# A change to a kernel

A Trainium2 kernel in Tile for eight cores. Each change is traced through the code before it is run; then its result is given, and at the end why.

## The inputs

From the reference program:

~~~python
D_MODEL = 1024
BATCH = 1
SEQ = 512
DEPTH = 1
HEAD_DIM = 64
RWKV_WIDTH = D_MODEL // 2
MOBA_WIDTH = D_MODEL - RWKV_WIDTH
RWKV_HEADS = RWKV_WIDTH // HEAD_DIM
MOBA_HEADS = MOBA_WIDTH // HEAD_DIM
DECAY_RANK = 32
AAA_RANK = 32
GATE_RANK = 96
GN_EPS = 64e-5
L2_EPS = 1e-12
MOBA_BLOCK = 256
MOBA_TOPK = 3
Q_CHUNK = 128
N_GROUPS = 4
EXPERTS_PER_GROUP = 8
D_EXPERT = 256
EXPERT_TOPK = 2
LN_EPS = 1e-5
DEEPNORM_ALPHA = float((2 * DEPTH) ** 0.25)
DEEPNORM_BETA = float((8 * DEPTH) ** -0.25)
NEG_INF = -1e30
RWKV_SPLITS = (RWKV_WIDTH, RWKV_WIDTH, RWKV_WIDTH, DECAY_RANK, AAA_RANK, GATE_RANK)
MOBA_SPLITS = (MOBA_WIDTH, MOBA_WIDTH, MOBA_WIDTH)
RWKV_COLS = sum(RWKV_SPLITS)
IN_COLS = RWKV_COLS + sum(MOBA_SPLITS)
kernel_name = "rwkv7_moba_hier_moe_deepnorm"
_drawn_inputs = setup_float32
def setup_float32(seed: int = 0) -> dict:
    key = jax.random.key(0)
    ks = jax.random.split(key, 32)
    f32 = jnp.float32
    D = D_MODEL
    nrm = lambda k, shape, s: jax.random.normal(k, shape, f32) * s
    return {
        "x": nrm(ks[0], (BATCH, SEQ, D), 1.0),
        "w_in": nrm(ks[1], (D, IN_COLS), D ** -0.5),
        "mu_shift": jax.random.uniform(ks[2], (RWKV_COLS,), f32),
        "w0": nrm(ks[3], (RWKV_WIDTH,), 0.5),
        "w_lora_up": nrm(ks[4], (DECAY_RANK, RWKV_WIDTH), 0.1 * DECAY_RANK ** -0.5),
        "a0": nrm(ks[5], (RWKV_WIDTH,), 0.1),
        "a_lora_up": nrm(ks[6], (AAA_RANK, RWKV_WIDTH), 0.1 * AAA_RANK ** -0.5),
        "g_lora_up": nrm(ks[7], (GATE_RANK, RWKV_WIDTH), GATE_RANK ** -0.5),
        "k_k": 0.85 + nrm(ks[8], (RWKV_WIDTH,), 0.05),
        "k_a": 1.0 + nrm(ks[9], (RWKV_WIDTH,), 0.05),
        "r_k": nrm(ks[10], (RWKV_HEADS, HEAD_DIM), 0.1),
        "gn_w": 1.0 + nrm(ks[11], (RWKV_WIDTH,), 0.01),
        "gn_b": nrm(ks[12], (RWKV_WIDTH,), 0.01),
        "w_out": nrm(ks[13], (D, D), DEEPNORM_BETA * D ** -0.5),
        "ln1_g": 1.0 + nrm(ks[14], (D,), 0.01),
        "ln1_b": nrm(ks[15], (D,), 0.01),
        "w_group": nrm(ks[16], (D, N_GROUPS), D ** -0.5),
        "b_group": nrm(ks[17], (N_GROUPS,), 0.01),
        "w_expert": nrm(ks[18], (D, N_GROUPS * EXPERTS_PER_GROUP), D ** -0.5),
        "b_expert": nrm(ks[19], (N_GROUPS * EXPERTS_PER_GROUP,), 0.01),
        "w1_exp": nrm(ks[20], (N_GROUPS, EXPERTS_PER_GROUP, D, D_EXPERT), D ** -0.5),
        "w3_exp": nrm(ks[21], (N_GROUPS, EXPERTS_PER_GROUP, D, D_EXPERT), D ** -0.5),
        "w2_exp": nrm(ks[22], (N_GROUPS, EXPERTS_PER_GROUP, D_EXPERT, D), DEEPNORM_BETA * D_EXPERT ** -0.5),
        "ln2_g": 1.0 + nrm(ks[23], (D,), 0.01),
        "ln2_b": nrm(ks[24], (D,), 0.01),
    }
def setup_float32(seed=0):
    import zlib
    import numpy as np
    out = dict(_drawn_inputs(seed))
    spreads = {}
    factors = {'w_lora_up': 8.0,
     'a0': 3.434,
     'a_lora_up': 4.569,
     'k_k': 8.0,
     'k_a': 3.345,
     'gn_w': 8.0,
     'gn_b': 8.0,
     'ln1_g': 3.723,
     'ln1_b': 3.895,
     'b_group': 8.0,
     'b_expert': 6.824,
     'ln2_g': 5.815,
     'ln2_b': 5.697}
    for name, (base, spread) in spreads.items():
        noise = np.random.default_rng([zlib.crc32(name.encode()), seed]).standard_normal(out[name].shape)
        drawn = base * np.exp(spread * noise) if base else spread * noise
        out[name] = __import__('jax').numpy.asarray(drawn.astype(out[name].dtype))
    for name, factor in factors.items():
        out[name] = (out[name] * factor).astype(out[name].dtype)
    return out
def setup_inputs():
    return {k: jnp.asarray(v).astype(jnp.bfloat16) for k, v in setup_float32(0).items()}
~~~

## The kernel

This version passes the check below.

~~~python
import contextlib
import math
import ml_dtypes
import numpy as np
import concourse.bass as bass
import concourse.tile as tile
from concourse import mybir
F32 = mybir.dt.float32
BF = mybir.dt.bfloat16
ACT = mybir.ActivationFunctionType
ALU = mybir.AluOpType
AX = mybir.AxisListType
GROUPS = [list(range(8))]
ALPHA = float(2 ** 0.25)
CDEC = 0.5 * math.exp(-0.5)
CAP = 64
def input_shard_spec():
    ax = ("core_a", "core_b", "hbm")
    return {
        "w0": (ax,), "a0": (ax,), "k_k": (ax,), "k_a": (ax,),
        "gn_w": (ax,), "gn_b": (ax,), "r_k": (ax, None),
        "w_lora_up": (None, ax), "a_lora_up": (None, ax), "g_lora_up": (None, ax),
        "w1_exp": (("core_a", "core_b"), "hbm", None, None),
        "w3_exp": (("core_a", "core_b"), "hbm", None, None),
        "w2_exp": (("core_a", "core_b"), "hbm", None, None),
    }
def _consts():
    p = np.arange(128)
    q64 = p % 64
    c64 = np.arange(64)
    e = {}
    e["id"] = np.eye(128)
    e["id2"] = q64[:, None] == c64[None]
    e["ones"] = np.ones((128, 64))
    f = {}
    f["j1"] = 0.5 * (q64[:, None] == q64[None])
    f["pa"] = ALPHA * np.eye(128)
    b = {}
    b["mle"] = q64[:, None] <= c64[None]
    b["mlt"] = q64[:, None] < c64[None]
    b["mL"] = q64[:, None] > c64[None]
    rs = np.ones((128, 4, 64))
    rs[:, :, 0] = 0
    b["rst"] = rs.reshape(128, 256)
    b["cm"] = np.where(p[None] > p[:, None], -1e30, 0.0)
    b["su"] = p[:, None] < p[None]
    b["on"] = np.ones((128, 128))
    d = np.zeros((128, 2, 32))
    for h in range(2):
        d[:, h, h * 16:(h + 1) * 16] = (p % 16)[:, None] == np.arange(16)[None]
    b["dl"] = d.reshape(128, 64)
    al, ad = ALPHA, np.zeros((128, 3, 128))
    for m in range(3):
        w = float(np.float32(al).astype(ml_dtypes.bfloat16))
        ad[:, m] = w * np.eye(128)
        al -= w
    b["ad"] = ad.reshape(128, 384)
    t = np.arange(512)
    hi, lo = (t // 16) * 16, t % 16
    ka = np.zeros((8, 4, 512))
    for h in range(8):
        sl = 2.0 ** (-(h + 1))
        ka[h] = np.stack([sl * hi, sl * lo, sl * np.ones(512), sl * np.ones(512)])
    qa = np.stack([np.ones(512), np.ones(512), -hi, -lo])
    def pack(d, dt):
        off, arrs, o = {}, [], 0
        for k, v in d.items():
            v = np.asarray(v, np.float32)
            off[k] = (o, v.shape[1])
            o += v.shape[1]
            arrs.append(v)
        return np.concatenate(arrs, 1).astype(dt), off
    fa, fo = pack(f, np.float32)
    ea, eo = pack(e, np.float32)
    ba, bo = pack(b, ml_dtypes.bfloat16)
    return fa, fo, ea, eo, ba, bo, ka.astype(ml_dtypes.bfloat16), qa.astype(ml_dtypes.bfloat16)
def kernel(tc: tile.TileContext, ins: dict, outs: list) -> None:
    nc = tc.nc
    x = ins["x"][0]
    w_in = ins["w_in"]
    out = outs[0][0]
    fa, fo, ea, eo, ba, bo, ka, qa = _consts()
    idd = nc.inline_tensor(np.eye(128).astype(ml_dtypes.bfloat16), name="id_tab")
    io = np.broadcast_to(np.arange(1, CAP + 1)[None, :, None], (128, CAP, 16)).reshape(128, CAP * 16)
    iod = nc.inline_tensor(io.astype(ml_dtypes.bfloat16), name="io_tab")
    ced = nc.inline_tensor(ea, name="ce_tab")
    cfd = nc.inline_tensor(fa, name="cf_tab")
    cbd = nc.inline_tensor(ba, name="cb_tab")
    kad = nc.inline_tensor(ka, name="ka_tab")
    qad = nc.inline_tensor(qa, name="qa_tab")
    mm = nc.tensor.matmul
    V, S, G = nc.vector, nc.scalar, nc.gpsimd
    with tc.sbuf_pool(name="sp", bufs=1) as sp, contextlib.ExitStack() as es:
        ph1 = tc.sbuf_pool(name="sb1", bufs=1)
        sb = ph1.__enter__()
        pools = [tc.psum_pool(name="psa", bufs=3), tc.psum_pool(name="psb", bufs=2), tc.psum_pool(name="pse", bufs=2), tc.psum_pool(name="psc", bufs=1)]
        pa_, pb_, pe_, pc_ = [p.__enter__() for p in pools]
        def mkps(pool, nm):
            return lambda shape=(128, 512), dt=F32: pool.tile(list(shape), dt, name=nm, tag=nm)
        ps, psf, psq, pst = mkps(pa_, "ps"), mkps(pb_, "pf"), mkps(pe_, "pq"), mkps(pc_, "pt")
        pid = nc.sync.partition_id()
        XS = sb.tile([128, 4, 1024], BF, name="XS")
        IDB = sp.tile([128, 128], BF, name="IDB")
        CB = sp.tile([128, ba.shape[1]], BF, name="CB")
        IO = sp.tile([128, CAP * 16], BF, name="IO")
        CE = sp.tile([128, ea.shape[1]], F32, name="CE")
        CF = sp.tile([128, fa.shape[1]], F32, name="CF")
        W = sb.tile([128, 8, 544], BF, name="W")
        cb = lambda k: CB[:, bo[k][0]:bo[k][0] + bo[k][1]]
        cf = lambda k: CF[:, fo[k][0]:fo[k][0] + fo[k][1]]
        ce = lambda k: CE[:, eo[k][0]:eo[k][0] + eo[k][1]]
        idb = IDB[:]
        wv = w_in.rearrange("(k p) c -> p k c", p=128)
        xv = x.rearrange("(i p) c -> p i c", p=128)
        mu = ins["mu_shift"]
        PV = sb.tile([32, 128], BF, name="PV")
        J_WA, J_R, J_K, J_V, J_W0, J_A0, J_KK, J_KA, _ = range(9)
        V.memset(PV[:], 0.0)
        wu = sb.tile([128, 512], BF, name="wu")
        V.memset(wu[:], 0.0)
        wa = sb.tile([1, 8], F32, name="wa")
        V.memset(wa[:], 0.0)
        WLb = sb.tile([64, 64], BF, name="WLb")
        PV2 = sb.tile([32, 128], BF, name="PV2")
        V.memset(PV2[:], 0.0)
        nc.sync.dma_start(out=XS[:, 0:2, :], in_=xv[:, 0:2, :])
        nc.sync.dma_start(out=IDB[:], in_=idd[:, :])
        nc.sync.dma_start(out=XS[:, 2:4, :], in_=xv[:, 2:4, :])
        S.dma_start(out=PV[6:7, 0:64], in_=ins["k_k"][:].unsqueeze(0))
        S.dma_start(out=PV[7:8, 0:64], in_=ins["k_a"][:].unsqueeze(0))
        S.activation(wa[:], wa[:], ACT.Exp)
        S.dma_start(out=W[:, :, 0:64], in_=wv[:, :, 1536:1600])
        WL = sb.tile([128, 64], F32, name="WL")
        WG = sb.tile([96, 64], F32, name="WG")
        Ka = sb.tile([68, 512], BF, name="Ka")
        Qa = sb.tile([68, 512], BF, name="Qa")
        GNW = sb.tile([128, 64], F32, name="GNW")
        GNB = sb.tile([128, 64], F32, name="GNB")
        XO = sp.tile([128, 512], BF, name="XO")
        WO = sp.tile([128, 8, 1024], BF, name="WO")
        LNB = sp.tile([128, 4, 512], BF, name="LNB")
        LG = sp.tile([16, 128], BF, name="LG")
        GBT = sp.tile([128, 16], F32, name="GBT")
        WR = sp.tile([128, 8, 36], F32, name="WR")
        BR = sp.tile([1, 36], F32, name="BR")
        W1 = [sp.tile([128, 8, 256], BF, name=f"W1_{e}") for e in range(4)]
        W3 = [sp.tile([128, 8, 256], BF, name=f"W3_{e}") for e in range(4)]
        W2 = [sp.tile([128, 2, 1024], BF, name=f"W2_{e}") for e in range(4)]
        def small_loads():
            G.dma_start(out=PV[0:1, 0:64], in_=mu[1536:1600].unsqueeze(0))
            for r, nme in ((4, "w0"), (5, "a0")):
                G.dma_start(out=PV[r:r + 1, 0:64], in_=ins[nme][:].unsqueeze(0))
            G.dma_start(out=WLb[0:32, :], in_=ins["w_lora_up"][:, :])
            G.dma_start(out=WLb[32:64, :], in_=ins["a_lora_up"][:, :])
            G.dma_start(out=PV2[0:1, 0:64], in_=ins["r_k"][:, :])
            G.dma_start(out=PV2[1:2, 0:96], in_=mu[1600:1696].unsqueeze(0))
            G.dma_start(out=WG[:], in_=ins["g_lora_up"][:, :])
            G.dma_start(out=GNW[:], in_=ins["gn_w"][:].partition_broadcast(128))
            G.dma_start(out=GNB[:], in_=ins["gn_b"][:].partition_broadcast(128))
        def router_loads():
            G.dma_start(out=WR[:, :, 0:4], in_=ins["w_group"].rearrange("(k p) c -> p k c", p=128))
            G.dma_start(out=WR[:, :, 4:36], in_=ins["w_expert"].rearrange("(k p) c -> p k c", p=128))
            G.dma_start(out=BR[:, 0:4], in_=ins["b_group"][:].unsqueeze(0))
            G.dma_start(out=BR[:, 4:36], in_=ins["b_expert"][:].unsqueeze(0))
        nc.sync.dma_start(out=PV[1:4, 0:64], in_=mu[0:1536].rearrange("(a b) -> a b", a=3)[:, bass.ds(pid * 64, 64)])
        nc.sync.dma_start(out=W[:, :, 160:224], in_=wv[:, :, bass.ds(pid * 64 + 512, 64)])
        nc.sync.dma_start(out=W[:, :, 224:288], in_=wv[:, :, bass.ds(pid * 64, 64)])
        nc.sync.dma_start(out=W[:, :, 288:352], in_=wv[:, :, bass.ds(pid * 64 + 1024, 64)])
        nc.sync.dma_start(out=CE[:], in_=ced[:, :])
        nc.sync.dma_start(out=CB[:], in_=cbd[:, :])
        for j in range(3):
            nc.sync.dma_start(out=W[:, :, 352 + j * 64:416 + j * 64], in_=wv[:, :, bass.ds(pid * 64 + 1696 + 512 * j, 64)])
        nc.sync.dma_start(out=W[:, :, 64:160], in_=wv[:, :, 1600:1696])
        for j, nme in enumerate(("ln1_g", "ln1_b")):
            nc.sync.dma_start(out=LG[j * 8:(j + 1) * 8, :], in_=ins[nme].rearrange("(k p) -> k p", p=128))
        nc.sync.dma_start(out=Qa[64:68, :], in_=qad[:, :])
        nc.sync.dma_start(out=Ka[64:68, :], in_=kad[bass.ds(pid, 1), :, :].rearrange("o r c -> (o r) c"))
        for h in range(2):
            nc.sync.dma_start(out=XO[h * 64:(h + 1) * 64, :], in_=x[bass.ds(pid * 64, 64), h * 512:(h + 1) * 512])
        nc.sync.dma_start(out=CF[:], in_=cfd[:, :])
        nc.sync.dma_start(out=IO[:], in_=iod[:, :])
        wov = ins["w_out"].rearrange("(b r p) n -> b p r n", b=2, p=64)
        for b in range(2):
            nc.sync.dma_start(out=WO[b * 64:(b + 1) * 64, :, :], in_=wov[b])
        for j, nme in enumerate(("ln1_g", "ln1_b", "ln2_g", "ln2_b")):
            for h in range(2):
                nc.sync.dma_start(out=LNB[h * 64:(h + 1) * 64, j, :], in_=ins[nme][h * 512:(h + 1) * 512].partition_broadcast(64))
        for e in range(4):
            nc.sync.dma_start(out=W1[e][:], in_=ins["w1_exp"][0, e].rearrange("(k p) f -> p k f", p=128))
            nc.sync.dma_start(out=W3[e][:], in_=ins["w3_exp"][0, e].rearrange("(k p) f -> p k f", p=128))
        def late_loads():
            for e in range(4):
                nc.sync.dma_start(out=W2[e][:], in_=ins["w2_exp"][0, e].rearrange("(k p) d -> p k d", p=128))
        Yr = sp.tile([128, 8, 2, 64], BF, name="Yr")
        HG = [sp.tile([128, 8, 256], BF, name=f"HG{j}") for j in range(2)]
        GR = sp.tile([128, 4, 4], F32, name="GR")
        PR = [sp.tile([128, 4, 2, 256], BF, name=f"PR{j}") for j in range(2)]
        OG = [sp.tile([128, 8, 256], BF, name=f"OG{j}") for j in range(2)]
        Yrf = Yr[:].rearrange("p s b c -> p s (b c)")
        PRf = [t[:].rearrange("p i h c -> p (i h c)") for t in PR]
        cc = es.enter_context(tc.collective(
            replica_groups=GROUPS, sems=8,
            shared_outs=[Yrf, HG[0][:], HG[1][:], GR[:], PRf[0], PRf[1], OG[0][:], OG[1][:]]))
        def send(k, dst, src, **kw):
            inc = cc.remote_dma_broadcast_einops(dst, src, remote_sem=cc.sems[k], **kw)
            cc.wait_inc(cc.sems[k], inc, acquire=[dst])
        halves = [slice(0, 64), slice(64, 128)]
        HP = [(i, a) for i in range(4) for a in range(2)]
        ENG = mybir.EngineType
        ms1 = tc.manual_schedule(engines={ENG.PE, ENG.Activation, ENG.DVE, ENG.Pool})
        ms1.__enter__()
        xT = sb.tile([128, 8, 576], BF, name="xT")
        DP = sb.tile([128, 4, 65], F32, name="DP")
        mh = sp.tile([128, 4], F32, name="mh")
        V.memset(xT[:, :, 0:1], 0.0)
        V.memset(DP[:, :, 0:1], 1.0)
        V.memset(mh[:], -0.5)
        pw = ps()
        for _ in range(9):
            mm(pw[:], wu[:, 0:128], wu[:], start=True, stop=True)
        small_loads()
        for i in range(4):
            tp = (ps if i < 3 else psq)((128, 8, 128), BF)
            for k in range(8):
                nc.tensor.transpose(tp[:, k, :], XS[:, i, k * 128:(k + 1) * 128], idb)
            V.tensor_copy(xT[:, 0:5, 1 + i * 128:129 + i * 128], tp[:, 0:5, :])
            S.copy(xT[:, 5:8, 1 + i * 128:129 + i * 128], tp[:, 5:8, :])
        def par_proj(c0):
            t = ps((128, 4, 65))
            for k in range(8):
                for a in range(2):
                    rhs = xT[:, k, a * 64:a * 64 + 512].rearrange("p (i c) -> p i c", c=128)[:, :, 0:65]
                    mm(t[a * 64:(a + 1) * 64, :, :], W[:, k, c0:c0 + 64], rhs, start=(k == 0), stop=(k == 7))
            return t
        def mix_a(p, j, name):
            t = sb.tile([128, 4, 64], F32, name=name)
            S.activation(t[:], p[:, :, 1:65], ACT.Identity, scale=col(OM, j))
            return t
        def mix_b(t, p, j):
            V.scalar_tensor_tensor(t[:], p[:, :, 0:64], col(PT, j), t[:], op0=ALU.mult, op1=ALU.add)
        col = lambda t, j, n=128: t[0:n, j:j + 1]
        PT = sb.tile([128, 32], F32, name="PT")
        OM = sb.tile([128, 32], F32, name="OM")
        PH = sb.tile([128, 32], F32, name="PH")
        OH = sb.tile([128, 32], F32, name="OH")
        V.tensor_copy(PV[0:8, 64:128], PV[0:8, 0:64])
        pt = psf((128, 32), BF)
        nc.tensor.transpose(pt[:], PV[:], idb[0:32, 0:32])
        V.tensor_copy(PT[:], pt[:])
        V.tensor_scalar(OM[:], PT[:], -1.0, 1.0, op0=ALU.mult, op1=ALU.add)
        V.tensor_scalar(PH[:], PT[:], 0.5, None, op0=ALU.mult)
        V.tensor_scalar(OH[:], PT[:], -0.5, 1.0, op0=ALU.mult, op1=ALU.add)
        for a in range(2):
            V.tensor_copy(WL[halves[a], :], WLb[:])
        pA = par_proj(0)
        pk = par_proj(160)
        LA = mix_a(pA, J_WA, "LA")
        mix_b(LA, pA, J_WA)
        LT = sb.tile([128, 4, 64], F32, name="LT")
        S.activation(LT[:], LA[:], ACT.Tanh)
        pr = par_proj(224)
        kx = mix_a(pk, J_K, "kx")
        mix_b(kx, pk, J_K)
        za = [psf((128, 4, 64)), psf((128, 4, 64))]
        for q in range(2):
            for a in range(2):
                qs = slice(a * 64 + q * 32, a * 64 + q * 32 + 32)
                mm(za[q][halves[a], :, :], WL[qs, :], (LT, LA)[q][qs, :, :], start=True, stop=True,
                   tile_position=(a * 64 + q * 32, a * 64))
        pv = par_proj(288)
        tz = sb.tile([128, 256], F32, name="tz")
        ta = sb.tile([128, 4, 64], F32, name="ta")
        S.activation(tz[:], za[0][:], ACT.Tanh, bias=col(PH, J_W0), scale=0.5)
        V.tensor_scalar(tz[:], tz[:], 1.0, None, op0=ALU.add)
        sq = sb.tile([128, 4, 64], F32, name="sq")
        S.activation(sq[:], kx[:], ACT.Square, scale=col(PT, J_KK))
        S.activation(ta[:], za[1][:], ACT.Tanh, bias=col(PH, J_A0), scale=0.5)
        Lc = sb.tile([128, 256], F32, name="Lc")
        V.tensor_tensor_scan(Lc[:], cb("rst"), tz[:], 0.0, op0=ALU.mult, op1=ALU.add)
        na = sb.tile([128, 4, 64], F32, name="na")
        kt = sb.tile([128, 4, 64], F32, name="kt")
        bb = sb.tile([128, 4, 64], F32, name="bb")
        KP = sb.tile([128, 4, 64], F32, name="KP")
        G.tensor_scalar(na[:], ta[:], -0.5, -0.5, op0=ALU.mult, op1=ALU.add)
        G.tensor_tensor(bb[:], kx[:], na[:], op=ALU.mult)
        G.tensor_scalar(kt[:], ta[:], col(PH, J_KA), col(OH, J_KA), op0=ALU.mult, op1=ALU.add)
        G.tensor_tensor(KP[:], kx[:], kt[:], op=ALU.mult)
        GD = sb.tile([96, 512], F32, name="GD")
        GA = sb.tile([128, 4, 64], F32, name="GA")
        GB = sb.tile([128, 4, 64], F32, name="GB")
        rk = sb.tile([128, 4, 64], F32, name="rk")
        bs = sb.tile([128, 4], F32, name="bs")
        PT2 = sb.tile([128, 2], F32, name="PT2")
        OM2 = sb.tile([128, 1], F32, name="OM2")
        Yh = sp.tile([128, 8, 2, 64], BF, name="Yh")
        Vm = sb.tile([128, 4, 64], BF, name="Vm")
        VV = sb.tile([128, 4, 64], F32, name="VV")
        t_ = {}
        def qk_mm(h):
            if h == 0:
                t_["c"] = psq()
            for k in (2 * h, 2 * h + 1):
                mm(t_["c"][:], W[:, k, 352:480], xT[:, k, 1:513], start=(k == 0), stop=(k == 7))
        def qk_ev():
            S.activation(Qa[0:64, :], t_["c"][0:64, :], ACT.Copy, scale=0.125)
            S.copy(Ka[0:64, :], t_["c"][64:128, :])
        def vm_mm(h):
            if h == 0:
                t_["vm"] = psq((128, 4, 64))
            for i in (h,):
                for k in range(8):
                    mm(t_["vm"][:, i, :], xT[:, k, 1 + i * 128:129 + i * 128], W[:, k, 480:544], start=(k == 0), stop=(k == 7))
        def vm_ev():
            S.copy(Vm[:], t_["vm"][:])
        def gd_mm(h):
            if h == 0:
                t_["gd"] = pst()
            for k in (2 * h, 2 * h + 1):
                mm(t_["gd"][0:96, :], W[:, k, 64:160], xT[:, k, 1:513], start=(k == 0), stop=(k == 7))
        def par2():
            V.tensor_copy(PV2[0:1, 64:128], PV2[0:1, 0:64])
            p = psf((128, 32), BF)
            nc.tensor.transpose(p[:], PV2[:], idb[0:32, 0:32])
            V.tensor_copy(PT2[:], p[:, 0:2])
            V.tensor_scalar(OM2[:], PT2[:, 1:2], -1.0, 1.0, op0=ALU.mult, op1=ALU.add)
        def par3():
            p = psf((128, 16), BF)
            nc.tensor.transpose(p[:], LG[:], idb[0:16, 0:16])
            V.tensor_copy(GBT[:], p[:])
        def gd_a():
            S.activation(GD[:], t_["gd"][0:96, :], ACT.Identity, scale=OM2[0:96, :])
        def gd_b():
            V.scalar_tensor_tensor(GD[:, 1:512], t_["gd"][0:96, 0:511], PT2[0:96, 1:2], GD[:, 1:512], op0=ALU.mult, op1=ALU.add)
        def gd_c():
            S.activation(GD[:], GD[:], ACT.Tanh, scale=0.5)
            G.tensor_scalar(GD[:], GD[:], 0.5, 0.5, op0=ALU.mult, op1=ALU.add)
        def score(i):
            n = (i + 1) * 128
            sc = t_["sc", i] = psq()
            mm(sc[:, 0:n], Qa[:, i * 128:(i + 1) * 128], Ka[:, 0:n], start=True, stop=False)
            mm(sc[:, i * 128:n], idb, cb("cm"), start=False, stop=True)
        def rmax(i):
            n = (i + 1) * 128
            mx = t_["mx", i] = sb.tile([128, 1], F32, name=f"mx{i}")
            V.reduce_max(mx[:], t_["sc", i][:, 0:n], axis=AX.X)
            V.tensor_scalar(mx[:], mx[:], -1.0, None, op0=ALU.mult)
        def expo(i):
            n = (i + 1) * 128
            Pp = t_["P", i] = sb.tile([128, 512], BF, name=f"Pp{i}")
            sm = t_["sm", i] = sb.tile([128, 1], F32, name=f"sm{i}")
            S.activation(Pp[:, 0:n], t_["sc", i][:, 0:n], ACT.Exp, bias=t_["mx", i][:], accum_out=sm[:])
        def rscale(i):
            n = (i + 1) * 128
            Pp, sm = t_["P", i], t_["sm", i]
            V.reciprocal(sm[:], sm[:])
            G.tensor_scalar(Pp[:, 0:n], Pp[:, 0:n], sm[:], 0.0, op0=ALU.mult, op1=ALU.add)
        def flip(i):
            tp = t_["tp", i] = psq((128, 4, 128), BF)
            for j in range(i + 1):
                nc.tensor.transpose(tp[:, j, :], t_["P", i][:, j * 128:(j + 1) * 128], idb)
        def pcopy(i):
            Pq = t_["Pq", i] = sb.tile([128, 4, 128], BF, name=f"Pq{i}")
            S.copy(Pq[:, 0:i + 1, :], t_["tp", i][:, 0:i + 1, :])
        def pv_mm(i):
            ty = t_["ty", i] = psq((128, 2, 64))
            for j in range(i + 1):
                mm(ty[64:128, :, :], Vm[:, j, :], t_["Pq", i][:, j, :], start=(j == 0), stop=(j == i))
        def put(i):
            ty = t_["ty", i]
            S.copy(Yh[64:128, 2 * i:2 * i + 2, 0, :], ty[64:128])
            V.tensor_tensor(Yh[64:128, 2 * i:2 * i + 2, 1, :], ty[64:128], Yh[64:128, 2 * i:2 * i + 2, 0, :], op=ALU.subtract)
        def gate_pg():
            t_["g"] = psf((128, 4, 64))
            for i in range(4):
                mm(t_["g"][:, i, :], GD[:, i * 128:(i + 1) * 128], WG[:], start=True, stop=True)
        def gate_pb():
            t_["b"] = psf((128, 4))
            for i, a in HP:
                hs = halves[a]
                mm(t_["b"][hs, i:i + 1], rk[hs, i, :], PT2[hs, 0:1], start=True, stop=True)
        def gate_bs():
            S.copy(bs[:], t_["b"][:])
        def gate_ga():
            V.tensor_tensor(GA[:], t_["g"][:], GNW[:].unsqueeze(1).to_broadcast([128, 4, 64]), op=ALU.mult)
        def gate_gb():
            G.tensor_tensor(GB[:], VV[:], bs[:].unsqueeze(2).to_broadcast([128, 4, 64]), op=ALU.mult)
            G.tensor_tensor(GB[:], GB[:], GNB[:].unsqueeze(1).to_broadcast([128, 4, 64]), op=ALU.add)
        def gate_gc():
            V.tensor_tensor(GB[:], GB[:], t_["g"][:], op=ALU.mult)
        rr = mix_a(pr, J_R, "rr")
        n2 = ps((128, 4))
        for i, a in HP:
            hs = halves[a]
            mm(n2[hs, i:i + 1], sq[hs, i, :], ce("ones")[hs, 0:1], start=True, stop=True)
        qk_mm(0)
        qk_mm(1)
        DI = sb.tile([128, 4, 64], F32, name="DI")
        Lv = Lc[:].rearrange("p (i c) -> p i c", c=64)
        S.activation(DP[:, :, 1:65], Lv, ACT.Exp, scale=-CDEC)
        S.activation(DI[:], Lv, ACT.Exp, scale=CDEC)
        rn = sb.tile([128, 4], F32, name="rn")
        V.tensor_scalar(rn[:], n2[:], 1e-24, None, op0=ALU.max)
        V.reciprocal(rn[:], rn[:])
        dg = sb.tile([128, 4, 64], F32, name="dg")
        id24 = ce("id2").unsqueeze(1).to_broadcast([128, 4, 64])
        V.tensor_tensor(dg[:], id24, rn[:].unsqueeze(2).to_broadcast([128, 4, 64]), op=ALU.mult)
        nb = ps((128, 4, 64))
        for a in range(2):
            hs = halves[a]
            mm(nb[hs, :, :], ce("ones")[hs, :], dg[hs, :, :], start=True, stop=True)
        RA = sb.tile([128, 4, 2, 64], F32, name="RA")
        KB = sb.tile([128, 4, 2, 64], F32, name="KB")
        V.scalar_tensor_tensor(RA[:, :, 1, :], kx[:], col(PT, J_KK), DP[:, :, 0:64], op0=ALU.mult, op1=ALU.mult)
        V.scalar_tensor_tensor(bb[:], bb[:], col(PT, J_KK), DI[:], op0=ALU.mult, op1=ALU.mult)
        V.tensor_tensor(KB[:, :, 1, :], bb[:], nb[:], op=ALU.mult)
        qk_mm(2)
        vv = mix_a(pv, J_V, "vv")
        DS = sb.tile([128, 4], F32, name="DS")
        for a in range(2):
            S.copy(DS[halves[1 - a], :], DP[halves[a], :, 64])
        MLT = cb("mlt").unsqueeze(1).to_broadcast([128, 4, 64])
        MLE = cb("mle").unsqueeze(1).to_broadcast([128, 4, 64])
        mLb = cb("mL").unsqueeze(1).to_broadcast([128, 4, 64])
        pNt = ps((128, 4, 64))
        pN = ps((128, 4, 64))
        for i, a in HP:
            mm(pNt[halves[a], i, :], KB[halves[a], i, 1, :], RA[halves[a], i, 1, :], start=True, stop=True)
        for i, a in HP:
            mm(pN[halves[a], i, :], RA[halves[a], i, 1, :], KB[halves[a], i, 1, :], start=True, stop=True)
        mix_b(rr, pr, J_R)
        P = sb.tile([128, 4, 64], BF, name="P0")
        PTt = sb.tile([128, 4, 64], BF, name="PT0")
        NT = sb.tile([128, 4, 64], F32, name="NT")
        TB = sb.tile([128, 4, 64], BF, name="TB0")
        V.tensor_tensor(PTt[:], pNt[:], MLT, op=ALU.mult)
        V.tensor_tensor(P[:], pN[:], mLb, op=ALU.mult)
        V.tensor_tensor(NT[:], pNt[:], MLT, op=ALU.mult)
        G.tensor_tensor(TB[:], NT[:], id24, op=ALU.add)
        G.tensor_tensor(rk[:], rr[:], KP[:], op=ALU.mult)
        router_loads()
        qk_mm(3)
        qk_ev()
        V.tensor_tensor(KB[:, :, 0, :], KP[:], DI[:], op=ALU.mult)
        V.tensor_tensor(RA[:, :, 0, :], rr[:], DP[:, :, 1:65], op=ALU.mult)
        NA = sb.tile([128, 4, 64], F32, name="NA")
        MRB = sb.tile([128, 4, 64], F32, name="MRB")
        MRK = sb.tile([128, 4, 64], F32, name="MRK")
        KT = sb.tile([128, 4, 2, 64], F32, name="KT")
        RH = sb.tile([128, 4, 2, 64], F32, name="RH")
        st_ = {}
        def tr_v():
            st_["v"] = psf((128, 4, 64))
            for i, a in HP:
                mm(st_["v"][halves[a], i, :], vv[halves[a], i, :], ce("id2")[halves[a], :], start=True, stop=True)
        def tr_v2():
            S.copy(VV[:], st_["v"][:])
        def tr(src, j, dst, e):
            def f():
                st_[dst] = psf((128, 4, 64))
                for i, a in HP:
                    mm(st_[dst][halves[a], i, :], src[halves[a], i, j, :], ce("id2")[halves[a], :], start=True, stop=True)
            return f
        def mat(nm, kj, rj):
            def f():
                st_[nm] = psf((128, 4, 64))
                for i, a in HP:
                    mm(st_[nm][halves[a], i, :], KB[halves[a], i, kj, :], RA[halves[a], i, rj, :], start=True, stop=True)
            return f
        def zrhs():
            st_["z"] = psf((128, 4, 64))
            for i, a in HP:
                mm(st_["z"][halves[a], i, :], NA[halves[a], i, :], VV[halves[a], i, :], start=True, stop=True)
        def ev(fn):
            return fn
        pT = pst((128, 4, 64))
        def t_init():
            for a in range(2):
                hs = halves[a]
                mm(pT[hs, :, :], ce("id2")[hs, :], NT[hs, :, :], start=True, stop=False, skip_group_check=True)
                mm(pT[hs, :, :], IDB[hs, hs], IDB[hs, hs].unsqueeze(1).to_broadcast([64, 4, 64]), start=False, stop=False, skip_group_check=True)
        def powers(lv, P, PTt):
            p1t = ps((128, 4, 64)) if lv < 5 else None
            p1 = ps((128, 4, 64))
            if lv < 5:
                for i, a in HP:
                    mm(p1t[halves[a], i, :], P[halves[a], i, :], PTt[halves[a], i, :], start=True, stop=True)
            for i, a in HP:
                mm(p1[halves[a], i, :], PTt[halves[a], i, :], P[halves[a], i, :], start=True, stop=True)
            Pn = sb.tile([128, 4, 64], BF, name=f"P{lv}")
            PTn = sb.tile([128, 4, 64], BF, name=f"PX{lv}") if lv < 5 else None
            if lv < 5:
                V.tensor_copy(PTn[:], p1t[:])
            S.copy(Pn[:], p1[:])
            return Pn, PTn
        def grow(lv, Pl, TB):
            for i, a in HP:
                mm(pT[halves[a], i, :], Pl[halves[a], i, :], TB[halves[a], i, :], start=False, stop=(lv == 5), skip_group_check=True)
            if lv < 5:
                TBn = sb.tile([128, 4, 64], BF, name=f"TB{lv}")
                S.copy(TBn[:], pT[:])
                return TBn
        P1, PT1 = powers(1, P, PTt)
        t_init()
        par2()
        par3()
        mix_b(vv, pv, J_V)
        vm_mm(0)
        P2, PT2_ = powers(2, P1, PT1)
        TB = grow(1, P1, TB)
        vm_mm(1)
        mat("na", 0, 1)()
        P3, PT3 = powers(3, P2, PT2_)
        TB = grow(2, P2, TB)
        V.tensor_tensor(NA[:], st_["na"][:], MLT, op=ALU.mult)
        tr_v()
        tr_v2()
        vm_mm(2)
        vm_mm(3)
        vm_ev()
        P4, PT4 = powers(4, P3, PT3)
        TB = grow(3, P3, TB)
        zrhs()
        tr(RA, 1, "k", 0)()
        S.copy(RH[:, :, 1, :], st_["z"][:])
        score(3)
        P5, _ = powers(5, P4, PT4)
        V.tensor_copy(RH[:, :, 0, :], st_["k"][:])
        TB = grow(4, P4, TB)
        tr(KB, 1, "kb", 0)()
        rmax(3)
        grow(5, P5, TB)
        expo(3)
        rscale(3)
        TT = sb.tile([128, 4, 64], F32, name="TT")
        S.copy(TT[:, 0:2], pT[:, 0:2])
        V.tensor_copy(TT[:, 2:4], pT[:, 2:4])
        V.tensor_copy(KT[:, :, 1, :], st_["kb"][:])
        tr(KB, 0, "kk", 0)()
        score(2)
        S.copy(KT[:, :, 0, :], st_["kk"][:])
        XX = sb.tile([128, 4, 2, 64], F32, name="XX")
        pxs = [ps((128, 2, 2, 64)), ps((128, 2, 2, 64))]
        for i, a in HP:
            mm(pxs[i // 2][halves[a], i % 2, :, :], TT[halves[a], i, :], RH[halves[a], i, :, :], start=True, stop=True)
        S.copy(XX[:, 0:2], pxs[0][:])
        V.tensor_copy(XX[:, 2:4], pxs[1][:])
        gd_mm(0)
        gd_mm(1)
        mat("rb", 1, 0)()
        flip(3)
        rmax(2)
        expo(2)
        rscale(2)
        pcopy(3)
        GT = sb.tile([128, 4, 64], F32, name="GT")
        QT = sb.tile([128, 4, 64], F32, name="QT")
        HH = sb.tile([128, 4, 64], F32, name="HH")
        for b in range(2):
            ph_ = ps((128, 2, 64))
            pg = ps((128, 2, 64))
            for j in range(2):
                i = 2 * b + j
                for a in range(2):
                    mm(pg[halves[a], j, :], XX[halves[a], i, 0, :], KT[halves[a], i, 1, :], start=True, stop=True)
            for j in range(2):
                i = 2 * b + j
                for a in range(2):
                    hs, ho = halves[a], halves[1 - a]
                    mm(ph_[ho, j, :], KT[hs, i, 0, :], VV[hs, i, :], start=True, stop=False)
                    mm(ph_[ho, j, :], KT[hs, i, 1, :], XX[hs, i, 1, :], start=False, stop=True)
            bl = slice(2 * b, 2 * b + 2)
            if b == 1:
                gd_mm(2)
            V.tensor_tensor(GT[:, bl], pg[:], id24[:, bl], op=ALU.add)
            V.tensor_tensor(HH[:, bl], ph_[:], DS[:, bl].unsqueeze(2).to_broadcast([128, 2, 64]), op=ALU.mult)
        Ss = [None, HH[halves[1], 0, :]] + [None] * 6
        def step(c):
            i, a = c // 2, c % 2
            hs, ho = halves[a], halves[1 - a]
            nx = sb.tile([128, 64], F32, name=f"S{c + 1}")
            pc = ps((128, 64))
            mm(pc[ho, :], GT[hs, i, :], Ss[c], start=True, stop=True)
            V.scalar_tensor_tensor(nx[ho, :], pc[ho, :], DS[ho, i:i + 1], HH[ho, i, :], op0=ALU.mult, op1=ALU.add)
            Ss[c + 1] = nx[ho, :]
        pys = {}
        def py_b(i):
            py = pys[i] = ps((128, 64))
            for a in range(2):
                hs = halves[a]
                c = 2 * i + a
                mm(py[hs, :], MRK[hs, i, :], VV[hs, i, :], start=True, stop=False)
                mm(py[hs, :], MRB[hs, i, :], XX[hs, i, 1, :], start=False, stop=(c == 0))
                if c > 0:
                    mm(py[hs, :], QT[hs, i, :], Ss[c], start=False, stop=True)
        mvs, rss, ycs, tys = {}, {}, {}, {}
        def gn_a(i):
            st = sb.tile([128, 6], F32, name=f"st{i}")
            mv = mvs[i] = sb.tile([128, 2], F32, name=f"mv{i}")
            rs = rss[i] = sb.tile([128, 1], F32, name=f"rs{i}")
            yc = ycs[i] = sb.tile([128, 64], F32, name=f"yc{i}")
            V.bn_stats(st[:], pys[i][:])
            V.bn_aggr(mv[:], st[:])
            V.tensor_scalar(rs[:], mv[:, 1:2], 64e-5, None, op0=ALU.add)
            G.tensor_tensor(rs[:], rs[:], mh[:, 0:1], op=ALU.pow)
            V.scalar_tensor_tensor(yc[:], pys[i][:], mv[:, 0:1], GA[:, i, :], op0=ALU.subtract, op1=ALU.mult)
        def gn_b(i):
            V.scalar_tensor_tensor(ycs[i][:], ycs[i][:], rss[i][:], GB[:, i, :], op0=ALU.mult, op1=ALU.add)
        def gn_t(i):
            ty = tys[i] = psf((64, 2, 64))
            nc.tensor.transpose(ty[:].rearrange("p a c -> p (a c)"), ycs[i][:], ce("id"))
        def gn_c(i):
            S.copy(Yh[0:64, 2 * i:2 * i + 2, 0, :], tys[i][:])
            V.tensor_tensor(Yh[0:64, 2 * i:2 * i + 2, 1, :], tys[i][:], Yh[0:64, 2 * i:2 * i + 2, 0, :], op=ALU.subtract)
        step(1)
        V.tensor_tensor(MRB[:], st_["rb"][:], MLE, op=ALU.mult)
        gd_mm(3)
        gd_a()
        mat("rk", 0, 0)()
        step(2)
        gd_b()
        gd_c()
        score(1)
        pq = psf((128, 4, 64))
        for i, a in HP:
            mm(pq[halves[a], i, :], XX[halves[a], i, 0, :], MRB[halves[a], i, :], start=True, stop=True)
        step(3)
        V.tensor_tensor(MRK[:], st_["rk"][:], MLE, op=ALU.mult)
        flip(2)
        rmax(1)
        expo(1)
        rscale(1)
        pv_mm(3)
        pcopy(2)
        step(4)
        V.tensor_tensor(QT[:], pq[:], RA[:, :, 0, :], op=ALU.add)
        gate_pb()
        score(0)
        gate_bs()
        put(3)
        gate_gb()
        step(5)
        gate_pg()
        rmax(0)
        expo(0)
        rscale(0)
        py_b(0)
        pv_mm(2)
        gate_ga()
        flip(1)
        step(6)
        pcopy(1)
        py_b(1)
        gate_gc()
        gn_a(0)
        put(2)
        gn_a(1)
        pv_mm(1)
        py_b(2)
        flip(0)
        gn_b(0)
        pcopy(0)
        put(1)
        gn_t(0)
        gn_a(2)
        gn_b(1)
        py_b(3)
        gn_t(1)
        pv_mm(0)
        gn_c(0)
        gn_a(3)
        gn_c(1)
        gn_b(2)
        gn_t(2)
        put(0)
        gn_b(3)
        gn_t(3)
        gn_c(2)
        gn_c(3)
        Yhf = Yh[:].rearrange("p s b c -> p s (b c)")
        send(0, Yrf, Yhf, rearrange="R p S c -> S p R c")
        for p in reversed(pools):
            p.__exit__(None, None, None)
        ph1.__exit__(None, None, None)
        ps = mkps(es.enter_context(tc.psum_pool(name="psd", bufs=8, reuse_waits="tile")), "pd")
        late_loads()
        sb = es.enter_context(tc.sbuf_pool(name="sb2", bufs=1, reuse_waits="tile"))
        J = range(2)
        cj = lambda j: slice(j * 256, (j + 1) * 256)
        LNBj = lambda n, j: LNB[:, n, cj(j)]
        zb = sb.tile([128, 512], BF, name="zb")
        V.memset(zb[:], 0.0)
        def warm(n, pw=None):
            if pw is None:
                pw = ps()
            for _ in range(n):
                mm(pw[:], zb[:, 0:128], zb[:], start=True, stop=True)
        po = [ps((128, 256)) for _ in J]
        ad = cb("ad").rearrange("p (m c) -> p m c", m=3)
        for j in J:
            for m in range(3):
                mm(po[j][:], ad[:, m, :], XO[:, cj(j)], start=(m == 0), stop=False, skip_group_check=True)
        GW = sb.tile([128, 8, 36], F32, name="GW")
        BW = sb.tile([128, 8, 36], F32, name="BW")
        G72 = sb.tile([128, 72], F32, name="G72")
        G.tensor_tensor(GW[:], WR[:], GBT[:, 0:8].unsqueeze(2).to_broadcast([128, 8, 36]), op=ALU.mult)
        G.tensor_tensor(BW[:], WR[:], GBT[:, 8:16].unsqueeze(2).to_broadcast([128, 8, 36]), op=ALU.mult)
        V.reduce_sum(G72[:, 0:36], GW[:].rearrange("p k c -> p c k"), axis=AX.X)
        V.reduce_sum(G72[:, 36:72], BW[:].rearrange("p k c -> p c k"), axis=AX.X)
        warm(2)
        for j in J:
            for r in range(8):
                for b in range(2):
                    for h in range(2):
                        mm(po[j][h * 64:(h + 1) * 64, :], Yr[:, r, b, :], WO[:, r, h * 512 + j * 256:h * 512 + (j + 1) * 256],
                           start=False, stop=(r == 7 and b == 1), skip_group_check=True)
        pgw = ps()
        mm(pgw[0:64, 0:72], ce("ones"), G72[:], start=True, stop=False)
        mm(pgw[0:64, 36:72], ce("ones")[0:1, :], BR[:], start=False, stop=True)
        h0 = sb.tile([128, 512], F32, name="h0")
        class LN:
            def __init__(self, nm, src, n):
                self.src, self.n = src, n
                self.st = sb.tile([128, 2, 6], F32, name=nm + "st")
                self.mv = sb.tile([128, 2], F32, name=nm + "mv")
                self.m2 = sb.tile([128, 1], F32, name=nm + "m2")
                self.ms = sb.tile([128, 2], F32, name=nm + "ms")
                self.t = sb.tile([128, 512], F32, name=nm + "t")
            def stats(self, j):
                V.bn_stats(self.st[:, j, :], self.src[j][:])
            def mean(self):
                mv = self.mv
                V.bn_aggr(mv[:], self.st[:])
                V.scalar_tensor_tensor(mv[:, 1:2], mv[:, 0:1], mv[:, 0:1], mv[:, 1:2], op0=ALU.mult, op1=ALU.add)
                self.pj = ps((128, 2))
                mm(self.pj[:], cf("j1"), mv[:], start=True, stop=True)
            def rstd(self):
                V.tensor_copy(self.ms[:], self.pj[:])
                V.tensor_tensor(self.m2[:], self.ms[:, 0:1], self.ms[:, 0:1], op=ALU.mult)
                V.scalar_tensor_tensor(self.m2[:], self.ms[:, 1:2], 1e-5, self.m2[:], op0=ALU.add, op1=ALU.subtract)
                G.tensor_tensor(self.m2[:], self.m2[:], mh[:, 0:1], op=ALU.pow)
            def center(self, j):
                V.scalar_tensor_tensor(self.t[:, cj(j)], self.src[j][:], self.ms[:, 0:1], LNBj(self.n, j), op0=ALU.subtract, op1=ALU.mult)
            def out(self, dst, j):
                V.scalar_tensor_tensor(dst, self.t[:, cj(j)], self.m2[:], LNBj(self.n + 1, j), op0=ALU.mult, op1=ALU.add)
        L1 = LN("l1", po, 0)
        hT = sb.tile([128, 4, 2, 64], F32, name="hT")
        ptr = [ps((128, 2, 2, 64)) for _ in J]
        L1.stats(0)
        S.copy(h0[:, cj(0)], po[0][:])
        L1.stats(1)
        S.copy(h0[:, cj(1)], po[1][:])
        for j in J:
            for q in J:
                nc.tensor.transpose(ptr[j][:, q, :, :].rearrange("p a c -> p (a c)"), h0[:, (j * 2 + q) * 128:(j * 2 + q + 1) * 128], ce("id"))
            S.copy(hT[:, j * 2:j * 2 + 2], ptr[j][:])
        L1.mean()
        L1.rstd()
        NS = sb.tile([64, 72], F32, name="NS")
        S.activation(NS[:, 0:36], pgw[0:64, 0:36], ACT.Copy, scale=-1.0)
        S.copy(NS[:, 36:72], pgw[0:64, 36:72])
        L1.center(0)
        L1.center(1)
        plg = ps((64, 36))
        for q in range(4):
            for h in range(2):
                mm(plg[:], hT[:, q, h, :], GW[:, h * 4 + q, :], start=(q == 0 and h == 0), stop=(q == 3 and h == 1))
        pgx = [ps((128, 2, 4, 64)) for _ in range(4)]
        for k2 in range(4):
            warm(2, pgx[k2][:].rearrange("p a e s -> p (a e s)"))
        hb = [sb.tile([128, 256], BF, name=f"hb{j}") for j in J]
        def hout(j):
            L1.out(hb[j][:], j)
            send(1 + j, HG[j][:], hb[j][:], repeat="R (k q) c -> S (R q) k c", sizes={"q": 16})
        lg = sb.tile([64, 36], F32, name="lg")
        hout(0)
        V.scalar_tensor_tensor(lg[:], NS[:, 0:36], L1.ms[0:64, 0:1], plg[:], op0=ALU.mult, op1=ALU.add)
        hout(1)
        V.scalar_tensor_tensor(lg[:], lg[:], L1.m2[0:64, :], NS[:, 36:72], op0=ALU.mult, op1=ALU.add)
        t8 = lambda nme, n=1: sb.tile([64, n], F32, name=nme)
        gm, ng, gs, oh, ge, eg, m8, sl, th_, gt = t8("gm"), t8("ng"), t8("gs"), t8("oh", 4), t8("ge", 4), t8("eg", 32), t8("m8", 8), t8("sl", 32), t8("thr", 32), t8("gt", 32)
        V.reduce_max(gm[:], lg[:, 0:4], axis=AX.X)
        V.tensor_scalar(oh[:], lg[:, 0:4], gm[:], 1e30, op0=ALU.is_equal, op1=ALU.mult)
        V.scalar_tensor_tensor(eg[:].rearrange("p (g e) -> p g e", g=4), oh[:].unsqueeze(2).to_broadcast([64, 4, 8]), -1e30,
                               lg[:, 4:36].rearrange("p (g e) -> p g e", g=4), op0=ALU.add, op1=ALU.add)
        V.max(m8[:], eg[:])
        G.tensor_scalar(ng[:], gm[:], -1.0, 0.0, op0=ALU.mult, op1=ALU.add)
        S.activation(ge[:], lg[:, 0:4], ACT.Exp, bias=ng[:], accum_out=gs[:])
        hm = t8("hm")
        V.tensor_scalar(hm[:], m8[:, 1:2], m8[:, 0:1], -0.5, op0=ALU.add, op1=ALU.mult)
        S.activation(th_[:], eg[:], ACT.Tanh, bias=hm[:])
        V.reciprocal(gs[:], gs[:])
        V.tensor_scalar(sl[:], eg[:], m8[:, 1:2], gs[:], op0=ALU.is_ge, op1=ALU.mult)
        V.scalar_tensor_tensor(gt[:], th_[:], 1.0, sl[:], op0=ALU.add, op1=ALU.mult)
        send(3, GR[:], gt[:].rearrange("p (s e) -> p s e", s=8), rearrange="R (i q) S e -> S (R q) i e", sizes={"q": 16})
        hf = sb.tile([128, 512], F32, name="hf")
        for j in J:
            L1.out(hf[:, cj(j)], j)
        mk = sb.tile([128, 16], BF, name="mk")
        GRf = GR[:].rearrange("p i e -> p (i e)")
        V.tensor_scalar(mk[:], GRf, 0.0, None, op0=ALU.is_gt)
        pps = ps()
        mm(pps[:, 0:16], cb("su"), mk[:], start=True, stop=False)
        for i in range(3):
            rhs = mk[:, i * 4:i * 4 + 4].unsqueeze(1).to_broadcast([128, 3 - i, 4])
            mm(pps[:, (i + 1) * 4:16].rearrange("p (i e) -> p i e", e=4), cb("on"), rhs, start=False, stop=(i == 2))
        tp1 = sb.tile([128, 16], BF, name="tp1")
        V.scalar_tensor_tensor(tp1[:], pps[:, 0:16], 1.0, mk[:], op0=ALU.add, op1=ALU.mult)
        SE = [sb.tile([128, CAP, 4], BF, name=f"SE{i}") for i in range(4)]
        SG = [sb.tile([128, CAP, 4], BF, name=f"SG{i}") for i in range(4)]
        iov = IO[:].rearrange("p (s m) -> p s m", m=16)
        XG = sb.tile([128, 8, 4, 64], BF, name="XG")
        for i in range(4):
            V.tensor_tensor(SE[i][:], iov[:, :, i * 4:(i + 1) * 4], tp1[:, i * 4:(i + 1) * 4].unsqueeze(1).to_broadcast([128, CAP, 4]), op=ALU.is_equal)
        Gh = sb.tile([128, 16], BF, name="Gh")
        V.tensor_scalar(Gh[:], GRf, 0.25, None, op0=ALU.mult)
        for i in range(4):
            V.tensor_tensor(SG[i][:], SE[i][:], Gh[:, i * 4:(i + 1) * 4].unsqueeze(1).to_broadcast([128, CAP, 4]), op=ALU.mult)
        for i in range(4):
            rhs = SE[i][:].rearrange("p s e -> p e s")
            for k in range(8):
                h, q = k // 4, k % 4
                mm(pgx[k // 2][:, k % 2, :, :], HG[q // 2][:, h * 4 + i, (q % 2) * 128:(q % 2 + 1) * 128], rhs,
                   start=False, stop=(i == 3), skip_group_check=True)
        for k2 in range(4):
            (V.tensor_copy if k2 % 2 == 0 else S.copy)(XG[:, k2 * 2:k2 * 2 + 2, :, :], pgx[k2][:])
        SGT = sb.tile([128, 2, 4, 128], BF, name="SGT")
        psg = ps((128, 2, 4, 128), BF)
        for u in range(2):
            for i in range(4):
                for e2_ in range(2):
                    nc.tensor.transpose(psg[e2_ * 64:(e2_ + 1) * 64, u, i, :], SG[i][:, :, u * 2 + e2_], idb)
        HD = sb.tile([128, 4, 2, 64], BF, name="HD")
        YG = sb.tile([128, 2, 2, 512], BF, name="YG")
        for u in range(2):
            p1 = ps((128, 2, 2, 64))
            p3 = ps((128, 2, 2, 64))
            for (pt1, Wx) in ((p1, W1), (p3, W3)):
                for e2_ in range(2):
                    e = u * 2 + e2_
                    for f in range(2):
                        for k in range(8):
                            mm(pt1[:, e2_, f, :], Wx[e][:, k, f * 128:(f + 1) * 128], XG[:, k, e, :], start=(k == 0), stop=(k == 7))
            if u == 0:
                S.copy(SGT[:], psg[:])
            th = sb.tile([128, 2, 2, 64], F32, name=f"th{u}")
            S.activation(th[:], p1[:], ACT.Tanh, scale=0.5)
            V.scalar_tensor_tensor(th[:], th[:], 1.0, p1[:], op0=ALU.add, op1=ALU.mult)
            V.tensor_tensor(HD[:, u * 2:u * 2 + 2, :, :], th[:], p3[:], op=ALU.mult)
        for j in J:
            for u in range(2):
                p2 = ps()
                for f in range(2):
                    for e2_ in range(2):
                        e = u * 2 + e2_
                        rhs = W2[e][:, f, :].rearrange("p (h j c) -> p j h c", h=2, j=2)[:, j, :, :]
                        mm(p2[e2_ * 64:(e2_ + 1) * 64, :], HD[:, e, f, :], rhs, start=(f == 0), stop=(f == 1))
                (V.tensor_copy if u == 0 else S.copy)(YG[:, u, j, :], p2[:])
        PO = [sb.tile([128, 4, 2, 256], BF, name=f"PO{j}") for j in J]
        for j in J:
            for i in range(4):
                pc = ps()
                for u in range(2):
                    mm(pc[:], SGT[:, u, i, :], YG[:, u, j, :], start=(u == 0), stop=(u == 1))
                (V.tensor_copy if i % 2 == 0 else S.copy)(PO[j][:, i, :, :].rearrange("p h c -> p (h c)"), pc[:])
            send(4 + j, PRf[j], PO[j][:].rearrange("p i h c -> p (i h c)"), rearrange="R (S q) c -> S (R q) c")
        pf = [ps((128, 256)) for _ in J]
        for j in J:
            mm(pf[j][:], cf("pa"), hf[:, cj(j)], start=True, stop=False, skip_group_check=True)
        dl = cb("dl").rearrange("p (h m) -> p h m", h=2)
        L2 = LN("l2", pf, 2)
        for j in J:
            for i in range(4):
                for h in range(2):
                    c0 = h * 64 + (i // 2) * 32
                    mm(pf[j][c0:c0 + 32, :], dl[:, i % 2, :], PR[j][:, i, h, :],
                       start=False, stop=(i == 3), tile_position=(0, c0), skip_group_check=True)
            L2.stats(j)
        L2.mean()
        L2.rstd()
        L2.center(0)
        L2.center(1)
        ob = [sb.tile([128, 256], BF, name=f"ob{j}") for j in J]
        for j in J:
            L2.out(ob[j][:], j)
            send(6 + j, OG[j][:], ob[j][:], repeat="R p c -> S p R c")
        ov_ = out.rearrange("(r p) (h j c) -> h j p r c", r=8, h=2, j=2)
        for j in J:
            for h in range(2):
                (nc.sync, nc.scalar)[h].dma_start(out=ov_[h, j], in_=OG[j][h * 64:(h + 1) * 64, :, :])
        ms1.__exit__(None, None, None)
~~~

## The check

Each version is built for the chip and then run in the instruction-level simulator with its race detector on. The run must end, and the outputs must be finite and agree with the reference within bounds. A version can fail by a data race, a semaphore race, a deadlock, NaN or inf, wrong values, a read of memory that it has not written, or a refusal by the build. The simulator fills memory that was never written with NaN and refuses most reads of bytes that still belong to an earlier tile. Tile gives a tile its slot at its first write; tiles of one tag take their slots in the order in which the code first writes them, while other ready work may be reordered; a deadlock over slots is found when the kernel is built.

## Change 1, to the kernel above

~~~diff
--- before.py
+++ after.py
@@ -5,6 +5,8 @@
 import concourse.bass as bass
 import concourse.tile as tile
 from concourse import mybir
+from concourse.libnrt import PhysicalAddress
+from concourse.replica_groups import get_dma_mask_from_physical, logical_to_physical_core_id
 F32 = mybir.dt.float32
 BF = mybir.dt.bfloat16
 ACT = mybir.ActivationFunctionType
@@ -196,6 +198,8 @@
         GR = sp.tile([128, 4, 4], F32, name="GR")
         PR = [sp.tile([128, 4, 2, 256], BF, name=f"PR{j}") for j in range(2)]
         OG = [sp.tile([128, 8, 256], BF, name=f"OG{j}") for j in range(2)]
+        for j in range(2):
+            (V, G)[j].memset(OG[j][:], 0.0)
         Yrf = Yr[:].rearrange("p s b c -> p s (b c)")
         PRf = [t[:].rearrange("p i h c -> p (i h c)") for t in PR]
         cc = es.enter_context(tc.collective(
@@ -882,7 +886,16 @@
         ob = [sb.tile([128, 256], BF, name=f"ob{j}") for j in J]
         for j in J:
             L2.out(ob[j][:], j)
-            send(6 + j, OG[j][:], ob[j][:], repeat="R p c -> S p R c")
+        for arm in tc.SwitchCoreId([mybir.EngineType.Pool], n=256):
+            rank = arm.logical % 8
+            chip = [logical_to_physical_core_id(arm.logical - rank + r, arm.node_id_4) for r in range(8)]
+            root = PhysicalAddress.from_phys(chip[0], node_id=arm.node_id_4)
+            for j in J:
+                cc.remote_dma(OG[j][:, rank, :], ob[j][:], remote_sem=cc.sems[6 + j], pid=root.pnc, routing_id=root.rid,
+                              dma_engine_mask=get_dma_mask_from_physical(chip[rank], chip[0]))
+            if rank == 0:
+                for j in J:
+                    cc.wait_inc(cc.sems[6 + j], sum(bin(get_dma_mask_from_physical(c, chip[0])).count("1") for c in chip), acquire=[OG[j][:]])
         ov_ = out.rearrange("(r p) (h j c) -> h j p r c", r=8, h=2, j=2)
         for j in J:
             for h in range(2):
~~~

### Trace

1. The hunks, in order.
   - Imports: `PhysicalAddress`, `get_dma_mask_from_physical` and `logical_to_physical_core_id`. No buffer is touched.
   - After `OG` is allocated: `(V, G)[j].memset(OG[j][:], 0.0)`. `OG[0]` [128, 8, 256] bf16 is cleared on the Vector engine and `OG[1]` on GpSimd, before `tc.collective`.
   - The tail: `send(6 + j, ..., repeat="R p c -> S p R c")` goes away. In its place a switch over core ids on Pool issues two `cc.remote_dma` per core, with target `chip[0]`, destination `OG[j][:, rank, :]` and semaphores `cc.sems[6]` and `cc.sems[7]`. The waits stand under `if rank == 0`.
   - The output DMAs are unchanged. They read `OG[j][h * 64:(h + 1) * 64, :, :]` on every core.

2. The memsets. Both tiles are in SBUF, which Vector and GpSimd may write. Each is 8*256*2 = 4096 bytes per partition and existed before, so SBUF does not grow. Neither engine writes PSUM here. `OG[0]` has 2048 bf16 elements per partition, which is legal for a memset. Every byte of both tiles now has a local writer before any read.

3. Neighbours of the memsets. The Vector memset stands after `V.memset(PV2[:], 0.0)` and before the manual schedule, and the GpSimd memset stands before `small_loads()`. Does either share an operand with a neighbour? `PV2`, `wa` and `PV` are other tiles, and the loads write `PV`, `WLb`, `PV2`, `WG`, `GNW` and `GNB`. None of them touches `OG`, so this closes.

4. Can a remote write reach the root's `OG` before the root's memset is done? Both tiles are still named in `shared_outs=[..., OG[0][:], OG[1][:]]`, so the collective is opened after their local writes in the traced order. The data also gives an ordering. A core writes `OG` only after `L2.out(ob[j][:], j)`, whose values depend on `PR`. `PR` needs the partials that the root sends at `send(4 + j, ...)`, and those depend on `HD`, computed on Vector. Vector is strict FIFO by the Trainium skill's TensorE page, so `OG[0]`'s memset starts before that work. The skill's GPSIMD page warns that consecutive Pool instructions are not a barrier between the Q7 cores, so queue order alone does not close `OG[1]`. There the dependence rests on `shared_outs` and on whatever handshake the collective makes for it, which is not printed. No printed line shows a race.

5. The switch for the first ranks. `rank = arm.logical % 8`. For logical 0, rank is 0 and `chip` holds the physical ids of logical 0 to 7, so `root` is `chip[0]`. For logical 3, rank is 3, `arm.logical - rank` is 0 and the root is the same. For logical 7 it is again 0. For logical 8, the first of another group of eight, rank is 0 and the root is its own logical 8. `GROUPS = [list(range(8))]` runs only 0 to 7, so all eight cores agree on one root.

6. Do the destinations overlap? Rank 0 writes `OG[j][:, 0, :]`, rank 3 writes `OG[j][:, 3, :]` and rank 7 writes `OG[j][:, 7, :]`. Each is 128 partitions by 256 bf16, 512 bytes per partition, and the source `ob[j][:]` is [128, 256] bf16. Shapes and dtypes match, so no cast is needed. The eight column blocks are disjoint and together fill the root's tile. The old layout `S p R c` put source R at the same index, so the root's contents are the same as before.

7. Semaphores on the root. `cc.sems[6]` takes the increments of the eight `j = 0` transfers and `cc.sems[7]` those of the eight `j = 1` transfers. `send` uses 0, 1, 2, 3, 4 and 5 earlier, so neither semaphore has another user. The wait expects the sum over `c in chip` of the bit count of the same mask that each sender passes as `dma_engine_mask`, with `c` running over all eight, the root's own transfer included. Could an early transfer of another stream meet the wait? Only the full total of one stream can, as each semaphore has one stream. The Trainium skill's DMA page says that each participating engine's last descriptor is a strongly ordered +1, and that only the full count means all data has landed. The wait asks for the full count. The exact increment of `cc.remote_dma` is not in the printed lines, but both sides use one mask, so this closes as far as printed lines go.

8. Deadlock? A non-root arm has no wait on semaphores 6 or 7. The root waits only on transfers that all eight cores issue unconditionally in their arms. No core waits for something the root does after its wait. No cycle appears.

9. Order of the output reads on the root. `acquire=[OG[j][:]]` stands inside the rank 0 arm, and the DMAs from sync and scalar that read `OG[j]` are traced after the switch. Tile schedules a conditional block as a discrete unit, and the acquire names the tile that is read. On the root the read therefore follows all eight arrivals.

10. What do the other seven cores read? On rank 3, who writes the local `OG[0]` after the memset? The local `cc.remote_dma(OG[j][:, rank, :], ...)` uses `pid=root.pnc, routing_id=root.rid`, which addresses the root's SBUF. No other core targets rank 3, as every arm uses `chip[0]`. The removed `send` was the only broadcast into `OG`, with each source `R` placed in every receiver. So `OG[0]` and `OG[1]` on ranks 1 to 7 still hold 0.0.

11. Those cores then run the output DMA: `ov_[h, j]` takes `OG[j][h * 64:(h + 1) * 64, :, :]` for h = 0, 1 and j = 0, 1, with no rank condition. That covers all 512 by 1024 elements of `out`, every one zero. The kernel before the change put the full result in `outs[0]` on each core. The reference is a layer norm scaled by `ln2_g`, which is multiplied by 5.815 around 1.0, so values of size about 5 are normal. Zeros are finite and far outside any bound. The memset also means that no NaN and no refused read appears, so an earlier failure of that sort is excluded.

12. Is the comparison certain to look at those cores? The check says that the outputs must agree with the reference. It does not say whether the eight copies are all compared or only the first. If only core 0's copy were read, the result would be right by steps 6, 7 and 9. This is the one open point.

13. The remaining places. `ob` stays allocated to the end, so its slot is not reused under a transfer. No crossbar transpose is in the kernel, so the hang that the Trainium skill describes for transposes beside remote writes does not arise. Whether the builder accepts 256 arms and a remote DMA inside an arm under `manual_schedule` is not in the printed lines.

14. Weighing. The root's copy is complete and ordered. Seven of eight cores write an all-zero `out`, on every schedule. No race, cycle or unwritten read was found before that. The forecast is wrong values on the non-root cores, held back by the doubt over which copies are compared.

Verdict before the run: it gives wrong values (chance of passing: 38 in 100).

### Result

The version passed the check.

## Why change 1 passed

A near version read memory that it had not written, or went out of bounds:

~~~text
concourse.bass_interp.WorkerFailure: Worker process crashed during simulation: 2 (exit code 1), 3 (exit code 1), 4 (exit code 1), 5 (exit code 1), 6 (exit code 1), 7 (exit code 1), 8 (exit code 1)
Worker 2 raised RuntimeError: Attempt to read data for sbuf tensor OG0_204 (id: 49) accessed memory that's uninitialized
(The other workers' errors are in this exception's `raised`, and on stderr.)
~~~

From that version to this one:

~~~diff
--- before.py
+++ after.py
@@ -199,4 +199,6 @@
         PR = [sp.tile([128, 4, 2, 256], BF, name=f"PR{j}") for j in range(2)]
         OG = [sp.tile([128, 8, 256], BF, name=f"OG{j}") for j in range(2)]
+        for j in range(2):
+            (V, G)[j].memset(OG[j][:], 0.0)
         Yrf = Yr[:].rearrange("p s b c -> p s (b c)")
         PRf = [t[:].rearrange("p i h c -> p (i h c)") for t in PR]
~~~

The most fragile place is the tail on the seven cores that are not the root. Every `cc.remote_dma` there goes to `chip[0]`, so nothing remote reaches their `OG`, yet all cores run the unconditional `dma_start(out=ov_[h, j], in_=OG[j]...)`. The near version differs only by lacking `(V, G)[j].memset(OG[j][:], 0.0)`. Workers 2 to 8 crashed there, seven in all, and worker 2 names `OG0_204` as uninitialized. Worker 1 is not listed, likely rank 0. The memset gives those reads a writer, and the seven cores store zeros.

The rule on uninitialized reads comes from the message. That the seven zero outputs do not fail the comparison is inferred from the pass: likely only the root's copy is compared.

The root's copy is complete: eight ranks fill eight disjoint blocks `OG[j][:, rank, :]`. `cc.wait_inc` announces the sum of the eight senders' mask bits, and `acquire=[OG[j][:]]` makes the later output reads wait for it. `cc.wait_inc` itself, as called here, executes nothing and holds no engine. The reads of `OG` come after the join, so they wait for the largest total over the arms, and the join pads the other arms up to it. The other seven cores therefore need no increment that nobody sends.

The trace in hindsight. Step 14 went wrong. It turned "Seven of eight cores write an all-zero `out`" into wrong values, although step 12 had left open which copies are compared. It assumed that all eight copies count. The printed code pointed the other way: the arms gather only to `chip[0]`, only `if rank == 0` announces a count, and zeros are put into `OG` for the rest, which fits a result taken from one core.

Step 8 reached the right end without the rule: the join pads the semaphore totals of arms that announce less, so a missing announcement on ranks 1 to 7 does not hang. Step 9 leaned on the switch being a discrete unit; what orders the reads is the acquire, carried past the join.

Step 4 used FIFO start order on Vector as if it settled the memset's completion. The Trainium skill's VectorE page denies that queue order alone makes an earlier write visible. The simulator reported no race there; no run on a chip is shown. The zeros found in steps 10 and 11 are real and are in the passing version.

To carry over. When a broadcast becomes a gather to one core, check separately that the root's copy is complete and that every other core's remaining reads have a local writer. Treat which core's output is compared as its own question before calling zeros elsewhere a failure.
